# A change to a kernel

A Trainium2 kernel in raw Bass for eight cores. Each change is traced through the code before it is run; then its result is given, and at the end why.

## The inputs

From the reference program:

~~~python
D_MODEL = 1024
BATCH = 1
SEQ = 128
DEPTH = 1
DEC_BATCH = 1
DEC_SEQ = 1024
PAST_LEN = 128
GRID_W = 64
N_ATT_HEADS = 8
ATT_HEAD_DIM = 64
ATT_WIDTH = N_ATT_HEADS * ATT_HEAD_DIM
WIN_ROWS = 8
WIN_COLS = 16
N_ML_HEADS = 4
ML_HEAD_DIM = 128
ML_WIDTH = N_ML_HEADS * ML_HEAD_DIM
MIX_WIDTH = ATT_WIDTH + ML_WIDTH
N_GATES = 4 * N_ML_HEADS
PROJ_WIDTH = 3 * ATT_WIDTH + 4 * ML_WIDTH + N_GATES
ML_CHUNK = 64
D_FF = 2816
CONV_WIDTH = 3
ROPE_THETA = 10000.0
Q_BLOCK = 128
EPS = 1e-6
kernel_name = 'hybrid_natten_mlstm_prefix_dit_step'
_drawn_inputs = setup_inputs
def setup_inputs(seed: int = 0) -> dict:
    key = jax.random.key(seed)
    ks = jax.random.split(key, 26)
    f32 = jnp.float32
    def nrm(k, shape, s=1.0):
        return jax.random.normal(k, shape, f32) * s
    L = DEPTH
    i_bias = nrm(ks[0], (L, 2, 1, N_ML_HEADS), 0.1)
    f_bias = jnp.linspace(3.0, 6.0, N_ML_HEADS, dtype=f32) + nrm(ks[1], (L, 2, 1, N_ML_HEADS), 0.1)
    b_gate = jnp.concatenate([i_bias, f_bias], axis=2).reshape(L, N_GATES)
    return {
        'x_prompt': nrm(ks[2], (BATCH, SEQ, D_MODEL)),
        'x_sample': nrm(ks[3], (DEC_BATCH, DEC_SEQ, D_MODEL)),
        'cache_k': nrm(ks[4], (DEC_BATCH, L, PAST_LEN, N_ATT_HEADS, ATT_HEAD_DIM)),
        'cache_v': nrm(ks[5], (DEC_BATCH, L, PAST_LEN, N_ATT_HEADS, ATT_HEAD_DIM)),
        'state_C': nrm(ks[6], (DEC_BATCH, L, 2, N_ML_HEADS, ML_HEAD_DIM, ML_HEAD_DIM), 0.1),
        'state_n': nrm(ks[7], (DEC_BATCH, L, 2, N_ML_HEADS, ML_HEAD_DIM), 0.1),
        'state_m': nrm(ks[8], (DEC_BATCH, L, 2, N_ML_HEADS), 0.5),
        'c': nrm(ks[9], (DEC_BATCH, D_MODEL)),
        'c_ctx': nrm(ks[10], (D_MODEL,)),
        'w_mod': nrm(ks[11], (L, D_MODEL, 6 * D_MODEL), 0.5 * D_MODEL ** -0.5),
        'b_mod': nrm(ks[12], (L, 6 * D_MODEL), 0.02),
        'norm1_g': 1.0 + nrm(ks[13], (L, D_MODEL), 0.02),
        'norm2_g': 1.0 + nrm(ks[14], (L, D_MODEL), 0.02),
        'w_in': nrm(ks[15], (L, D_MODEL, PROJ_WIDTH), D_MODEL ** -0.5),
        'b_gate': b_gate,
        'q_norm_g': 1.0 + nrm(ks[16], (L, ATT_HEAD_DIM), 0.02),
        'k_norm_g': 1.0 + nrm(ks[17], (L, ATT_HEAD_DIM), 0.02),
        'rpb': nrm(ks[18], (L, N_ATT_HEADS, 2 * WIN_ROWS - 1, 2 * WIN_COLS - 1), 0.1),
        'ml_norm_g': 1.0 + nrm(ks[19], (L, ML_WIDTH), 0.02),
        'w_out': nrm(ks[20], (L, MIX_WIDTH, D_MODEL), MIX_WIDTH ** -0.5),
        'w_up': nrm(ks[21], (L, D_MODEL, 2 * D_FF), D_MODEL ** -0.5),
        'conv_w': nrm(ks[22], (L, CONV_WIDTH, 2 * D_FF), CONV_WIDTH ** -0.5),
        'conv_b': nrm(ks[23], (L, 2 * D_FF), 0.02),
        'w_down': nrm(ks[24], (L, D_FF, D_MODEL), D_FF ** -0.5),
    }
def setup_inputs(seed=0):
    import zlib
    import numpy as np
    out = dict(_drawn_inputs(seed))
    spreads = {}
    factors = {'cache_k': 4.542,
     'cache_v': 3.4,
     'state_C': 8.0,
     'state_n': 8.0,
     'state_m': 8.0,
     'norm2_g': 8.0,
     'q_norm_g': 8.0,
     'k_norm_g': 8.203,
     'rpb': 49.611,
     'ml_norm_g': 25.117,
     'conv_b': 8.0}
    for name, (base, spread) in spreads.items():
        noise = np.random.default_rng([zlib.crc32(name.encode()), seed]).standard_normal(out[name].shape)
        drawn = base * np.exp(spread * noise) if base else spread * noise
        out[name] = __import__('jax').numpy.asarray(drawn.astype(out[name].dtype))
    for name, factor in factors.items():
        out[name] = (out[name] * factor).astype(out[name].dtype)
    return out
~~~

## The kernel

This version passes the check below. Parts that the changes do not touch are left out, as marked.

~~~python
from contextlib import ExitStack
import concourse.bass as bass
from concourse import mybir
F32 = mybir.dt.float32
F32R = mybir.dt.float32r
ALU = mybir.AluOpType
ACT = mybir.ActivationFunctionType
AX = mybir.AxisListType
CORES = 8
P = 128
D = 1024
KT = D // P
# ... lines 13 to 27 left out
BLK = 512
# ... lines 29 to 50 left out
S, S_MIX, S_END = 10, 10, 14
R, R_END, R_START = 12, 26, 12
WHOLE = (KT - 2, KT - 1)
def stream_order():
    out, at = [], [0]
    def mod(*blocks):
        out.extend(("m", b, k) for k in range(KT) for b in blocks)
# ... lines 58 to 87 left out
    slot, before, last = [], [], {}
# ... lines 89 to 227 left out
def keep_busy(pe, out, ones, n):
    for j in range(n):
        pe.matmul(out, ones, ones, start=True, stop=True)
# ... lines 231 to 237 left out
MATS = {}
# ... lines 239 to 241 left out
def project(nc, io, keep, w, right):
    with ExitStack() as ctx, ExitStack() as far:
# ... lines 244 to 257 left out
        keep["kT"] = kT = right.enter_context(nc.sbuf_tensor("keysT", [P, HP, KEYS], F32, side="right"))
        keep["v_at"] = v_at = right.enter_context(nc.sbuf_tensor("values", [P, AT, AW], F32, side="right"))
# ... lines 260 to 289 left out
        spare = ps("pj_spare", BLK)
# ... lines 291 to 309 left out
        mod_read = sem("pj_mod_read")
# ... lines 311 to 324 left out
        kv_done = sem("pj_kv_done")
        kv_read = sem("pj_kv_read")
        k_rope = sem("pj_k_rope")
        own_read = sem("pj_own_read")
        own_sum = sem("pj_own_sum")
        swap_done = sem("pj_swap_done")
        ak_done = sem("pj_ak_done")
        ak_squared = sem("pj_ak_squared")
        ak_summed = sem("pj_ak_summed")
        ak_rstd = sem("pj_ak_rstd")
        ak_scaled = sem("pj_ak_scaled")
        ak_turned = sem("pj_ak_turned")
        ak_read = sem("pj_ak_read")
        rms_in = sem("pj_rms_in")
        rms_sum = sem("pj_rms_sum")
        rms_rstd = sem("pj_rms_rstd")
        av_done = sem("pj_av_done")
        av_read = sem("pj_av_read")
        context_in = sem("pj_context_in")
        vec_link = sem("pj_vec_link")
        act_link = sem("pj_act_link")
        pool_link = sem("pj_pool_link")
        block = ctx.enter_context(nc.Block())
        SMALL = 16 * 6
        KV_BANKS = 5
        ones, ident = keep["ones"], mats[:, MATS["ident"]]
        def near_or_far(k, t):
            if t < NT:
                return [h_near[:, k, part, t * P:(t + 1) * P] for part in range(2)]
            return [h_far[:, k, part, t * P - NEAR:(t + 1) * P - NEAR] for part in range(2)]
        @block.sync
        def _(sp):
            def load_x(j, tokens, done):
                sp.dma_start(xT[:, 2 * j:2 * j + 2, tokens], io["xT"][:, 2 * j:2 * j + 2, tokens]).then_inc(done[j], 16)
            for j in range(4):
                load_x(j, slice(0, NEAR), near_in)
            w.load(sp, PLACE["m", 4, 0])
            for j in range(4):
                load_x(j, slice(NEAR, TOK), far_in)
            w.load(sp, PLACE["m", 10, 0] + R)
        @block.gpsimd
        def _(pool):
            link = Links(pool, pool_link)
            w.pool(pool, range(GATE_N + KT))
            pool.wait_ge(w.released, IN_AT[MK] + KT)
            pool.dma_start(kT[:, :, NEAR:], io["cache_kT"]).then_inc(context_in, 16)
            pool.dma_start(v_at[:, NT, :], io["cache_v"]).then_inc(context_in, 16)
            for t in range(NT):
                pool.wait_ge(ak_summed, t + 1)
                link.wait(pool.tensor_scalar(ak_sum[:, t, :], ak_sum[:, t, :], 1.0 / AD, EPS, ALU.mult, ALU.add))
                pool.tensor_tensor(ak_sum[:, t, :], ak_sum[:, t, :], half[:, :], ALU.pow).then_inc(ak_rstd, 1)
            pool.wait_ge(context_in, 32)
        def wait_kv(eng, b, t):
            if t == TT - 1:
                eng.wait_ge(w.released, IN_AT[b] + KT)
            else:
                eng.wait_ge(kv_done, (TT - 1) * (b - MV) + t + 1)
        def mod_out(blocks):
            at = slice(4 * blocks[0], 4 * blocks[-1] + 4)
            return (spare if blocks[0] < 8 else two)[:, at], at
        def mod_row_bank(b):
            return unit[0][0:1, :]
        def kv_bank(n):
            return (unit[0][:, :], unit[1][:, :], unit[2][:, :], two[:, 0:BLK], two[:, BLK:])[n % KV_BANKS]
        def own_banks(b):
            a = [rows[:, 0:BLK], rows[:, BLK:], unit[0][:, :], spare[:, :]] if b == MO else [two[:, 0:BLK], two[:, BLK:], unit[1][:, :], unit[2][:, :]]
            return [x[:, 0:2 * OWN] for x in a]
        def rms_cuts():
            n = 2 * OWN
            return [(slice(0, n), unit[0][:, 0:n]), (slice(n, 2 * n), spare[:, 0:n])]
        def token_bank(t):
            return (rows[:, 0:BLK], rows[:, BLK:], two[:, BLK:])[t % 3]
        def wait_tile(eng, b, t, done):
            if t == NT - 1:
                eng.wait_ge(w.released, IN_AT[b] + KT)
            else:
                eng.wait_ge(done, t + 1)
        @block.tensor
        def _(pe):
            def mod_slices(b, ks):
# ... lines 405 to 413 stand in the diff
                    if b not in MOD_ON_TENSOR:
                        pe.wait_ge(w.mod_used, (mod_turn(b) + 1) * KT)
                    row = b in MOD_ON_TENSOR
                    for j in range(4):
                        at = slice(j * P, (j + 1) * P)
                        part = mod_row_at[:, at] if row else acc[mod_turn(b) % 2][:, at]
                        mm = pe.matmul(mod_out((b,))[0][:, j:j + 1], part, ones[0:1 if row else P, 0:1], start=True, stop=True)
                    mm.then_inc(cols_done, 1)
            pe.wait_ge(ones_set, 1)
            pe.wait_ge(silu_c, 1)
            for j in range(KT // 2):
                pe.wait_ge(added, j + 1)
                for at in (slice(0, BLK), slice(BLK, NEAR)):
                    mm = pe.matmul(two[:, at], ones[:, :], sq_sum[j % 2][:, at], start=(j == 0), stop=(j == KT // 2 - 1))
                mm.then_inc(summed, 1)
            mod_slices(1, range(KT))
            mod_columns(0, 1)
            def gate_product(out, tokens, k, h, first, last):
                i = k // 4
                at = slice(k % 4 * P, k % 4 * P + P)
                return three(pe, out, w.parts(i, at), (h[:, k, 0, tokens], h[:, k, 1, tokens]), first, last)
            def gates_near(ks):
                for k in ks:
                    if k % 4 == 0:
                        w.wait_low(pe, k // 4)
                    pe.wait_ge(h_lo_near, k + 1)
                    gate_product(rows[:, 0:BLK], slice(0, BLK), k, h_near, k == 0, k == KT - 1)
                    gate_product(rows[:, BLK:NEAR], slice(BLK, NEAR), k, h_near, k == 0, False)
            def gates_far():
                for k in range(KT):
                    pe.wait_ge(h_lo_far, k + 1)
                    mm = gate_product(rows[:, NEAR:TOK], slice(0, FAR), k, h_far, False, k == KT - 1)
                    if k % 4 == 3:
                        mm.then_inc(w.released, 1)
            def sum_far():
                pe.wait_ge(far_added, KT - 1)
                pe.wait_ge(mod_read, 4)
                pe.matmul(spare[:, P:P + FAR], ones[:, :], far_sum, start=True, stop=True).then_inc(far_summed, 1)
            def token_tile(b, t, bank, last, ks=range(KT)):
                for k in ks:
                    if t == 0:
                        w.wait_low(pe, IN_AT[b] + k)
                    mm = three(pe, bank, near_or_far(k, t), w.parts(IN_AT[b] + k), k == 0, k == KT - 1)
                    if last:
                        mm.then_inc(w.released, 1)
                return mm
            def kv_block(b, first=0, between=lambda t: None):
                for t in range(first, TT):
                    n = TT * (b - MV) + t
                    if n >= KV_BANKS:
                        pe.wait_ge(kv_read, n - KV_BANKS + 1)
                    mm = token_tile(b, t, kv_bank(n), t == TT - 1)
                    if t < TT - 1:
                        mm.then_inc(kv_done, 1)
                    between(t)
            def own_block(b):
                for k in range(KT):
                    w.wait_low(pe, IN_AT[b] + k)
                    for c, bank in enumerate(own_banks(b)):
                        at = slice(c * P, c * P + P)
                        mm = pair(pe, bank, w.parts(IN_AT[b] + k, at), h_near[:, k, :, 0:OWN], k == 0, k == KT - 1)
                    mm.then_inc(w.released, 1)
            def rms_sums():
                pe.wait_ge(rms_in, 1)
                for at, bank in rms_cuts():
                    mm = pe.matmul(bank, mats[:, MATS["pairs"]], rms_sq[:, at], start=True, stop=True)
                mm.then_inc(rms_sum, 1)
            def ak_turn(t):
                pe.wait_ge(ak_scaled, t + 1)
                if t >= 2:
                    pe.wait_ge(ak_read, t - 1)
                for hp in range(HP):
                    mm = pe.transpose(unit[1 + t % 2][:, hp * P:(hp + 1) * P], ak_norm[t % 2][:, hp * P:(hp + 1) * P], ident)
                mm.then_inc(ak_turned, 1)
# ... lines 488 to 499 stand in the diff
                    mm = token_tile(MV, t, kv_bank(t), False, [k])
                    if k == KT - 1:
                        mm.then_inc(kv_done, 1)
                if k == KT // 2 + 1:
                    sum_far()
                gates_near([k])
            gates_far()
            kv_block(MV, KV_BANKS)
            def turn_weights():
                pe.wait_ge(weigh, 1)
                pe.wait_ge(own_rows, 1)
                for t in range(1, TT):
                    pe.transpose(rows[:, (t - 1) * RW:t * RW], run[:, t * P:(t + 1) * P], ident[0:RW, 0:RW])
                for t in range(2):
                    mm = pe.transpose(rows[:, (TT - 1 + t) * RW:(TT + t) * RW], nat[:, 0, t * P:(t + 1) * P], ident[0:RW, 0:RW])
                mm.then_inc(turned, 1)
            def beside_keys(t):
                for b, at in ((4, 1), (5, 4), (6, 5), (7, TT - 1)):
                    if t == at:
                        mod_columns(b)
                if t == 3:
                    turn_weights()
            kv_block(MK, 0, beside_keys)
            pe.wait_ge(kv_read, 2 * TT - 1)
            own_block(MQ)
            pe.wait_ge(kv_read, 2 * TT)
            pe.wait_ge(turned_read, 1)
            pe.wait_ge(mod_read, 8)
            own_block(MO)
            pe.wait_ge(own_sum, 4)
            own_block(AQ)
            pe.wait_ge(own_sum, 8)
            def wait_bank(n):
                if n == 2:
                    pe.wait_ge(own_sum, 12)
                elif n >= 3:
                    pe.wait_ge(*((ak_scaled, n - 2) if n - 3 < NT else (av_read, n - 2 - NT)))
            for t in range(NT):
                wait_bank(t)
                mm = token_tile(AK, t, token_bank(t), t == NT - 1)
                if t < NT - 1:
                    mm.then_inc(ak_done, 1)
                if t == 0:
                    for at, bank in rms_cuts():
                        mm = pe.matmul(bank, mats[:, MATS["swap"]], keep["q_ml"][:, :, :].rearrange("p h n -> p (h n)")[:, at], start=True, stop=True)
                    mm.then_inc(swap_done, 1)
                if t == 2:
                    rms_sums()
                if t >= 2:
                    ak_turn(t - 2)
            for t in range(NT):
                wait_bank(NT + t)
                mm = token_tile(AV, t, token_bank(NT + t), t == NT - 1)
                if t < NT - 1:
                    mm.then_inc(av_done, 1)
                if t < 2:
                    ak_turn(NT - 2 + t)
                if t == 1:
                    mod_columns(8)
                if t == NT - 1:
                    mod_columns(9)
        @block.scalar
        def _(act):
            link = Links(act, act_link)
            act.dma_start(cols[:, :], io["cols"]).then_inc(cols_in, 16)
            act.wait_ge(cols_in, 16)
            act.activation(csilu[:, :], cols[:, COLS["c"]], ACT.Silu).then_inc(silu_c, 1)
            for k in range(KT):
                act.wait_ge(near_in[k // 2], 16)
                if k >= 2:
                    act.wait_ge(added, k // 2)
                act.activation(sq[k % 2], xT[:, k, 0:NEAR], ACT.Square).then_inc(squared, 1)
            act.wait_ge(summed, KT // 2)
            link.wait(act.activation(rstd[:, 0:NEAR], two[:, 0:NEAR], ACT.Ln, scale=1.0 / D, bias=keep["eps"][:, 0:1]))
            act.activation(rstd[:, 0:NEAR], rstd[:, 0:NEAR], ACT.Exp, scale=-0.5).then_inc(rstd_done, 1)
            act.wait_ge(w.mod_taken, KT)
            act.activation(mod_row_at, mod_row_bank(1), ACT.Copy).then_inc(mod_row, 1)
            def set_h(k, tokens, hi, hi_done, done):
                at = dict(scale=gain[:, k:k + 1], bias=modc[:, mod_at(SH1, k):mod_at(SH1, k) + 1])
                act.activation(hi[:, k, 0, :], xT[:, k, tokens], ACT.Identity, **at).then_inc(hi_done, 1)
# ... lines 580 to 611 left out
            link.wait(act.activation(rstd[:, NEAR:], spare[:, P:P + FAR], ACT.Ln, scale=1.0 / D, bias=keep["eps"][:, 0:1]))
# ... lines 613 to 698 left out
        def _(dve):
# ... lines 700 to 702 left out
            dve.memset(ones[:, :], 1.0).then_inc(ones_set, 1)
# ... lines 704 to 723 left out
            def mod_take(*blocks):
                dve.wait_ge(cols_done, blocks[-1] + 1)
                bank, at = mod_out(blocks)
                dve.tensor_tensor(modc[:, at], bank, cols[:, COLS["b_mod"]][:, at], ALU.add).then_inc(mod_read, len(blocks))
# ... lines 728 to 743 left out
            def gain_of(part):
                mod_take(2 * part, 2 * part + 1)
                dve.wait_ge(mod_read, 2 * part + 2)
# ... lines 747 to 912 left out
def mix(nc, io, keep, w):
    with ExitStack() as ctx:
# ... lines 915 to 918 left out
        cols, mats, ones, pick = keep["cols"], keep["mats"], keep["ones"], keep["pick"]
# ... lines 920 to 963 left out
        both = sem("mx_both")
# ... lines 965 to 1026 left out
        def _(pe):
# ... lines 1028 to 1044 left out
            def read_out(n):
# ... lines 1046 to 1052 left out
                for part, (v, c) in enumerate((([v_ml[:, t, h, 0:MD] for t in range(2)], state[:, r, h, 0:MD]), ([ones[:, :]] * 2, n_rep[n % 2][:, :]))):
# ... lines 1054 to 1098 left out
            def head_sums(c):
# ... lines 1100 to 1102 left out
                pe.matmul(one[3][:, 0:2 * OWN], ones[:, :], hsq[:, 2 * c:2 * c + 2, :].rearrange("p h n -> p (h n)"), start=True, stop=True).then_inc(h_sum, 1)
# ... lines 1104 to 1117 left out
            for n in range(UNITS + 3):
# ... lines 1119 to 1124 left out
                if n >= UNITS:
                    keep_busy(pe, big[0][:, 0:P], ones[:, :], 4)
# ... lines 1127 to 1130 left out
            keep_busy(pe, big[0][:, 0:P], ones[:, :], 10)
        @block.scalar
        def _(act):
# ... lines 1134 to 1142 left out
            def spread_n(n):
# ... lines 1144 to 1146 left out
                act.activation(n_rep[n % 2][:, :], ones[:, :], ACT.Identity, scale=state[:, n % 2, n // 2, MD:HD]).then_inc(n_done, 1)
# ... lines 1148 to 1290 left out
def finish(nc, io, keep, w):
    with w.more, ExitStack() as ctx:
# ... lines 1293 to 1366 left out
        def _(pe):
# ... lines 1368 to 1392 left out
            for k in range(KT):
                pe.wait_ge(squared, k + 1)
                mm = pe.matmul(banks[0][:, 0, 0:OWN], keep["ones"][:, :], sq[:, k, :], start=(k == 0), stop=(k == KT - 1))
            mm.then_inc(summed, 1)
            for j in range(KT):
                mm = pe.matmul(banks[1][:, 0, j:j + 1], keep["mod_acc"][j // 4][:, j % 4 * P:(j % 4 + 1) * P], keep["ones"][:, 0:1], start=True, stop=True)
            mm.then_inc(g2_out, 1)
            keep_busy(pe, banks[1][:, 1, 0:P], keep["ones"][:, :], 9)
# ... lines 1401 to 1489 left out
        def _(dve):
# ... lines 1491 to 1501 left out
            def gated_by_columns(out, acc, gate, done, x, cols_done, end, beside=lambda k: None):
                for c in range(4):
                    dve.wait_ge(*((cols_done, c + 1) if c < 3 else (w.released, end)))
                    gated(out, [4 + c], acc, gate, done, x)
                    beside(4 + c)
# ... lines 1507 to 1594 left out
    before, after = np.arange(a - 1, -1, -1), np.arange(e, LAT)
    nb, na = a - lo, hi - e
    return np.concatenate([np.arange(a, e), before[:nb], after[:na], before[nb:], after[na:]])
def core_constants(core):
# ... lines 1599 to 1601 left out
    cos, sin = np.ones((TOK, 2, 32), f), np.zeros((TOK, 2, 32), f)
# ... lines 1603 to 1622 left out
    pairs = np.kron(np.eye(2, dtype=f), np.ones((AD, AD), f))
# ... lines 1624 to 1685 left out
    for core in range(CORES):
# ... lines 1687 to 1702 left out
def program(nc, io):
    with ExitStack() as ctx, ExitStack() as right:
        keep = {}
        def keeping(name, shape, dt=F32, to=ctx):
            keep[name] = to.enter_context(nc.sbuf_tensor("keep_" + name, shape, dt))
        w = Weights(nc, ctx, io)
        keeping("cols", [P, N_COLS])
        keeping("ones", [P, P])
# ... lines 1711 to 1751 left out
~~~

## The check

Each version is built for the chip and then run in the instruction-level simulator with its race detector on. The run must end, and the outputs must be finite and agree with the reference within bounds. A version can fail by a data race, a semaphore race, a deadlock, NaN or inf, wrong values, a read of memory that it has not written, or a refusal by the build. The simulator fills memory that was never written with NaN and refuses most reads of bytes that still belong to an earlier tile.

## Change 1, to the kernel above

~~~diff
--- before.py
+++ after.py
@@ -405,9 +405,9 @@
                 for k in ks:
                     raw = w.wait_raw(pe, ("m", b, k))
                     pe.matmul(mod_row_bank(b), csilu[:, k:k + 1], raw, start=(k == 0), stop=(k == KT - 1)).then_inc(w.mod_taken, 1)
-            def mod_columns(*blocks):
+            def mod_columns(*blocks, beside=0):
                 if blocks[0]:
-                    pe.wait_ge(mod_read, blocks[0])
+                    pe.wait_ge(mod_read, blocks[0] - beside)
                 if blocks[-1] in MOD_ON_TENSOR:
                     pe.wait_ge(mod_row, mod_turn(blocks[-1]) + 1)
                 for b in blocks:
@@ -488,12 +488,17 @@
             first, rest = range(KT // 2), range(KT // 2, KT)
             for k in first:
                 pe.wait_ge(h_lo_near, k + 1)
+                if k == KT // 2 - 1:
+                    mod_columns(2)
                 for t in range(KV_BANKS):
                     token_tile(MV, t, kv_bank(t), False, [k])
                 if k < 2:
                     gates_near([k])
-            mod_columns(2, 3)
-            gates_near([2, 3])
+            gates_near([2])
+            mod_columns(3, beside=1)
+            gates_near([3])
+            pe.wait_ge(mod_read, 4)
+            keep_busy(pe, spare[:, P:2 * P], ones[:, :], 12)
             for k in rest:
                 pe.wait_ge(h_lo_near, k + 1)
                 for t in range(KV_BANKS):
~~~

### Trace

1. The diff, hunk by hunk.
- Hunk 1: `mod_columns` gains `beside=0`; its first wait becomes `pe.wait_ge(mod_read, blocks[0] - beside)`. Semaphore `mod_read` only.
- Hunk 2a: `mod_columns(2)` now runs inside `for k in first`, at k = 3, before the five `token_tile` calls. It touches PSUM `spare[:, 8:12]`, `acc`, `w.mod_used`, `cols_done`.
- Hunk 2b: `mod_columns(2, 3)` and `gates_near([2, 3])` become `gates_near([2])`, `mod_columns(3, beside=1)`, `gates_near([3])`. It touches `spare[:, 12:16]` and `rows`.
- Hunk 2c: `pe.wait_ge(mod_read, 4)` and twelve `keep_busy` matmuls into `spare[:, 128:256]`, just before `for k in rest`.

2. The `mod_read` thresholds. Before: `mod_columns(2, 3)` waited `mod_read` >= 2. After: `mod_columns(2)` waits 2 - 0 = 2, and `mod_columns(3, beside=1)` waits 3 - 1 = 2. Without `beside`, block 3 would wait for 3. The vector side runs `mod_take(2 * part, 2 * part + 1)` in `gain_of`: for part 1 it waits `cols_done` >= 4 and then adds `len(blocks)` = 2. A wait for 3 would have been a cycle: the third count follows `cols_done` 4, which is block 3's own increment. With 2 it is met by the take of blocks 0 and 1. The other calls leave `beside` at 0, so (0, 1) still skips the wait, and 4 to 9 wait for 4 to 9 as before.

3. Could the vector engine read block 2 out of `spare` while the tensor engine writes block 3 there? The Trainium skill says under PSUM that two engines on one bank and quadrant at once is a hardware error even at different columns, so splitting the call could expose that. `mod_out((2,))` gives `spare[:, 8:12]`, `mod_out((3,))` gives `spare[:, 12:16]`, one bank. `mm.then_inc(cols_done, 1)` stands inside `for b in blocks`, so counts go 1, 2 for blocks 0 and 1, then 3 after block 2, 4 after block 3. The pair's take starts with `dve.wait_ge(cols_done, blocks[-1] + 1)`, which is 4. At count 3 it is still held, and the take of blocks 0 and 1 is complete by `mod_read` >= 2. No vector read falls between the two writes.

4. Does moving block 2 ahead of the k = 3 tiles add a circular wait? Its waits are `mod_read` >= 2 and, for a block not in `MOD_ON_TENSOR`, `w.mod_used` >= (mod_turn(2) + 1) * KT. What the move postpones is the tensor work at k = 3: five `token_tile(MV, t, ..., False, [3])` calls. With `last` False they do not increment `w.released`, and `kv_done` is incremented only at k = KT - 1 = 7. `gates_near` contains no increment at all; the gate slots are released in `gates_far`. So nothing postponed had any signal for the producers of `mod_used`. Whatever made block 2's sums before can make them without those tiles.

5. Conversely, block 3 now sits behind the k = 3 tiles and `gates_near([2])`. Before, the k = 3 tiles also preceded it, with `w.wait_low(pe, IN_AT[MV] + 3)` met when `cols_done` was still 2. `gates_near([2])` tests `k % 4 == 0`, false for 2, so it makes no low wait; its `h_lo_near` >= 3 was passed when k = 3 waited for 4. It adds no new dependency. `gates_near([3])` likewise needs 4, already met.

6. Does block 2 read an accumulator that is not finished, now that it runs earlier? Its matmuls use `acc[mod_turn(b) % 2]` after the same `mod_used` wait, whose threshold is unchanged. The definition of `mod_turn`, the producer and the stream's grouping of blocks 2 and 3 are left out. `mod` streams `for k in range(KT) for b in blocks`; if 2 and 3 were interleaved and counted jointly, 8 more uses would not finish block 2. The printed wait is, however, per block and was the same guard before, standing directly ahead of block 2's matmuls; the extra low wait for weight 3 that used to precede it is not shown to order `acc`. This is the residual doubt, and no printed line turns it into a fault.

7. Reuse of `acc`: an earlier `cols_done` = 3 may let a producer start the next block in block 2's accumulator. The increment rides on the last of block 2's four matmuls, and the Trainium skill says that matmuls start and complete in program order, so the accumulator has been read by then. Block 3's accumulator is still covered by count 4.

8. Open accumulation groups. During k = 0 to 7 the groups in `unit[0..2]` and both halves of `two` stay open, and the gate groups stay open in `rows`. The new `start=True` matmuls clear `has_written` over the whole bank they write. They write only `spare`, a separate tensor of `BLK` = 512 fp32 columns, one 2 KiB bank; `kv_bank` does not list it and the gates use `rows`. No partial sum is cleared.

9. The filler: `keep_busy(pe, spare[:, P:2 * P], ones[:, :], 12)` issues [128, 128] by [128, 128] fp32 products into columns 128 to 255, within 512. Operands are SBUF, the output PSUM; `ones` is [P, P], written by `dve.memset(...)` and awaited by `pe.wait_ge(ones_set, 1)`. The same helper with `ones[:, :]` is used in `mix`. Legal.

10. Does the filler collide with the vector read of `spare[:, 8:16]`? `pe.wait_ge(mod_read, 4)` comes directly before it, and `mod_read` reaches 4 on completion of the take's `tensor_tensor`. Later, at k = KT // 2 + 1 = 5, `sum_far` writes `spare[:, P:P + FAR]` with `start=True`, overwriting filler in tensor queue order, and only `far_summed` announces it. The scalar `Ln` reads `spare[:, P:P + FAR]`; its wait is left out, but `far_summed` is raised after all twelve fillers.

11. Can the new wait for 4 hang? The next tensor wait is `h_lo_near` >= 5. Each k needs a shift and a gain column; blocks 0 and 1 supply eight columns, enough for four tiles, and tiles 0 to 3 had already been awaited before blocks 2 and 3 existed. Tile 4 therefore needs the later pair, so `h_lo_near` >= 5 already implied `mod_read` = 4. The wait stands at the same point in the queue, with only filler between. Later `mod_read` values stay monotone: `mod_columns(4)` waits for 4, already met.

12. Weighing. No certain fault was found. The riskiest access is block 3's write and the filler into the bank the vector engine reads; `dve.wait_ge(cols_done, blocks[-1] + 1)` and `pe.wait_ge(mod_read, 4)` close it. The unseen `mod_used` counting of step 6 is a small remaining risk of a race. The forecast is that the version passes.

Verdict before the run: it passes the check (chance of passing: 86 in 100).

### Result

The version passed the check.

## Why change 1 passed

A near version failed with a data race:

~~~text
PsumBankConflict: PSUM bank conflict (core 0): DVE READ(pj_spare) and the earlier PE WRITE(pj_spare) both use PSUM bank 7, partitions 0-31, and nothing orders them: the earlier instruction is PE instruction #123 and engine DVE is only synchronized with PE instructions through #110.
Prior Instruction I-454 :  PE Matmult out=[dt.float32@pj_spare_set+128:[[512, 128], [1, 128]]] in=[dt.float32@keep_ones_set:[[128, 128], [1, 128]], dt.float32@keep_ones_set:[[128, 128], [1, 128]]] start_tensor_calc=True stop_tensor_calc=True tile_size=(128, 128) tile_position=(0, 0) 
[cut]
~~~

From that version to this one:

~~~diff
--- before.py
+++ after.py
@@ -498,4 +498,5 @@
             mod_columns(3, beside=1)
             gates_near([3])
+            pe.wait_ge(mod_read, 4)
             keep_busy(pe, spare[:, P:2 * P], ones[:, :], 12)
             for k in rest:
~~~

The riskiest place is the PSUM bank `spare`. The filler `keep_busy(pe, spare[:, P:2 * P], ones[:, :], 12)` writes columns 128 to 255, while the vector engine reads columns 8 to 15 of the same bank in `dve.tensor_tensor(modc[:, at], bank, ...)`. Disjoint columns do not help: the PSUM page states that two engines on one bank and quadrant at once collide, and the checker's message treats the bank the same way.

Block 3's last matmul raises `cols_done` to 4, which lets that read start; `dve.wait_ge(cols_done, blocks[-1] + 1)` orders it after the columns but says nothing about later tensor writes. `pe.wait_ge(mod_read, 4)` does: the count reaches 4 only when the read completes, so the filler starts afterwards.

The near version differs in that single line and shows what it prevents. Its message names a DVE read of `pj_spare` and an earlier PE write at `pj_spare_set+128` with `keep_ones_set` for both operands, which is a filler matmul, #123, while DVE is ordered only through PE #110.

The split of the columns is safe too: the pair's read waits for 4, so block 3's writes, after `mod_read` 2, meet no reader.

On a chip. No chip run of this version is shown, and a pass in the simulator leaves that open.

The trace in hindsight. Step 10 decided it: `pe.wait_ge(mod_read, 4)` "comes directly before" the filler, and the near version's message confirms that this wait was needed. Steps 2 and 3 also hold: counts 2, 3 and 4 recount, and no vector read falls between blocks 2 and 3.



Step 6 rested on the left-out producer of `mod_used`; the pass settles, for the simulator, that the earlier place of block 2 reads a finished accumulator. Step 10 noted that the wait before the scalar `Ln` is left out. Step 11's statement that tile 4 needs the later pair rests partly on left-out vector lines; the pass shows no hang.

To carry over. When filler matmuls are put into a PSUM bank that another engine reads, check that the tensor engine waits for that read to complete, even if the columns are disjoint.
